# A change to a kernel

A Trainium2 kernel in raw Bass. Each change is traced through the code before it is run; then its result is given, and at the end why.

## The inputs

From the reference program:

~~~python
D_MODEL = 2048
BATCH = 1
SEQ = 256
DEPTH = 1
MIX_WIDTH = D_MODEL
DIFF_WIDTH = MIX_WIDTH // 2
MLA_WIDTH = MIX_WIDTH - DIFF_WIDTH
DIFF_HEAD_DIM = 64
DIFF_V_DIM = 2 * DIFF_HEAD_DIM
DIFF_HEADS = DIFF_WIDTH // DIFF_V_DIM
DIFF_ROT_DIM = DIFF_HEAD_DIM // 4
ROPE_THETA = 500000.0
LAMBDA_INIT_STD = 0.1
MLA_V_DIM = 128
MLA_HEADS = MLA_WIDTH // MLA_V_DIM
MLA_NOPE_DIM = 128
MLA_ROPE_DIM = 64
MLA_ROPE_THETA = 10000.0
Q_LORA_RANK = D_MODEL // 4
KV_LORA_RANK = D_MODEL // 8
D_FF = 4 * D_MODEL
Q_BLOCK = 128
NORM_EPS = 1e-6
N_MOD = 6
DIFF_Q_COLS = DIFF_HEADS * 2 * DIFF_HEAD_DIM
DIFF_K_COLS = DIFF_HEADS * 2 * DIFF_HEAD_DIM
DIFF_V_COLS = DIFF_HEADS * DIFF_V_DIM
IN_COLS = DIFF_Q_COLS + DIFF_K_COLS + DIFF_V_COLS + Q_LORA_RANK + KV_LORA_RANK + MLA_ROPE_DIM
HEAD_DIM = 128
MOBA_HEADS = 8
MOBA_BLOCK = 256
MOBA_TOPK = 3
DSA_HEADS = 8
IDX_HEADS = 16
IDX_DIM = 64
DSA_TOPK_MAX = 256
D_FF_2 = 4 * D_MODEL
ROPE_THETA_2 = 10000.0
Q_CHUNK = 32
RMS_EPS = 1e-6
def setup_inputs(seed=0):
    out = dict(first_inputs(seed))
    for name, value in second_inputs(seed + 1).items():
        if name != "x":
            out[name + "_2"] = value
    return out
def setup_inputs(seed=0):
    import zlib
    import numpy as np
    out = dict(_drawn_inputs(seed))
    spreads = {}
    factors = {'g_norm_mix': 5.476,
     'lambda_q1': 3.966,
     'lambda_k1': 5.527,
     'lambda_q2': 8.0,
     'lambda_k2': 8.0,
     'g_diff_sub': 4.765,
     'g_q_a': 8.0,
     'g_kv_a': 6.742,
     'g_norm_ffn': 2.827,
     'g_pre_mix_2': 2.905,
     'g_post_mix_2': 16.339,
     'g_pre_ffn_2': 49.662,
     'g_post_ffn_2': 89.151}
    for name, (base, spread) in spreads.items():
        noise = np.random.default_rng([zlib.crc32(name.encode()), seed]).standard_normal(out[name].shape)
        drawn = base * np.exp(spread * noise) if base else spread * noise
        out[name] = __import__('jax').numpy.asarray(drawn.astype(out[name].dtype))
    for name, factor in factors.items():
        out[name] = (out[name] * factor).astype(out[name].dtype)
    return out
~~~

## The kernel

This version passes the check below. Parts that the changes do not touch are left out, as marked.

~~~python
from contextlib import ExitStack
import numpy as np
import concourse.bass as bass
from concourse import mybir
ALU = mybir.AluOpType
ACT = mybir.ActivationFunctionType
AX = mybir.AxisListType
F32 = mybir.dt.float32
F32R = mybir.dt.float32r
I32 = mybir.dt.int32
P = 128
D = 2048
S = 256
# ... lines 14 to 31 left out
NC = 512
CHUNK = CK * NC
# ... lines 34 to 51 left out
def constants():
# ... lines 53 to 74 left out
    parts = [("ident", np.eye(P)), ("ones", np.ones((P, P))), ("turn64", turn(64, 32)),
# ... lines 76 to 83 left out
    return np.ascontiguousarray(np.concatenate([m for _, m in parts], 1).astype(np.float32)), at
# ... lines 85 to 97 left out
def build(nc, A, out, at):
# ... lines 99 to 108 left out
    with ctx:
# ... lines 110 to 121 left out
        consts = sb("consts_sb", [P, at["inv_d"][1]])
# ... lines 123 to 137 left out
        ps = ctx.enter_context(nc.psum_tensor("ps", [P, 8, 512], F32))
        def const(name):
            a, b = at[name]
            return consts[:, a:b]
        ident, ones = const("ident"), const("ones")
# ... lines 143 to 150 left out
        mod_rows = work[:, 2, NC:2 * NC]
# ... lines 152 to 182 left out
        ada_used, acc_cleared, seg_reduced, mod_ready = (sem(n) for n in ("ada_used", "acc_cleared", "seg_reduced", "mod_ready"))
# ... lines 184 to 258 left out
        norm_at = {name: i for i, (name, _) in enumerate(NORMS)}
        block = ctx.enter_context(nc.Block())
        @block.sync
        def _(sp):
            def load(dst, src):
                sp.dma_start(dst, src).then_inc(consts_landed, 16)
            load(consts[:, :], A["consts"])
# ... lines 266 to 313 left out
            def slot(n, width=NC):
                return raw[n % RAW][:, 0:CK * width].rearrange("p (t n) -> p t n", n=width)
            def groups(n0, d, w, col, per, t0=0):
                for u in range(2):
                    for c in range(per):
                        n = n0 + u * per + c
                        chunk(n, d, (slot(n), w[:, bass.ds(t0 + CK * c, CK), bass.ds(col + u * NC, NC)]))
            def loop(phase, w, col, pairs, per=FULL):
                n0 = first[phase][0]
                with sp.Fori(0, pairs) as i:
                    groups(n0, i * (2 * per), w, i * (2 * NC) + col, per)
            w = tiled["w_in"]
            for pair in range(2):
                groups(2 * FULL * pair, 0, w, 2 * pair * NC, FULL)
            groups(first["v1"][0], 0, w, 4 * NC, FULL)
            for c in range(FULL):
                n = first["qlat"][0] + c
                chunk(n, 0, (slot(n), w[:, CK * c:CK * c + CK, 6 * NC:7 * NC]))
            for c in range(FULL):
                n = first["kvlat"][0] + c
                rows = w[:, CK * c:CK * c + CK, 7 * NC:7 * NC + 320]
# ... lines 335 to 343 left out
            for c in range(4):
                n = first["kvb"][0] + c
                chunk(n, 0, (slot(n), tiled["w_kv_b"][:, :, c * NC:(c + 1) * NC]))
            for p, (g, q, c) in enumerate(OUT1):
                n = first["out1"][0] + p
                chunk(n, 0, (slot(n), tiled["w_out"][:, CK * c:CK * c + CK, q * NC:(q + 1) * NC]))
                if 2 <= p < 2 * KT - 4:
                    scale_half(p + 4)
            def feed_forward(phase, w1, w2):
                n0 = first[phase][0]
                with sp.Fori(0, QUARTERS) as q:
                    with sp.Fori(0, 2) as i:
                        groups(n0, q * (8 * FULL) + i * (2 * FULL), w1, q * D + i * (2 * NC), FULL)
                    with sp.Fori(0, 2) as i:
                        groups(n0 + 4 * FULL, q * (8 * FULL) + i * (2 * FULL), w2, i * (2 * NC), FULL, q * KT)
# ... lines 359 to 361 left out
            groups(first["v2a"][0], 0, w, 4 * NC, FULL)
            groups(first["qi2"][0], 0, w, 12 * NC, FULL)
            for c in range(FULL):
                n = first["ki2"][0] + c
                rows = w[:, CK * c:CK * c + CK, 14 * NC:14 * NC + 80]
                chunk(n, 0, (slot(n, 144)[:, :, IDX_DIM:144], rows), (slot(n, 144)[:, :, 0:IDX_DIM], rows[:, :, 0:IDX_DIM]))
            loop("qk2b", w, 6 * NC, 2)
            groups(first["v2b"][0], 0, w, 10 * NC, FULL)
            loop("gates", w, 14 * NC + 80, 4)
# ... lines 371 to 374 left out
            for q in range(4):
                sp.wait_ge(y_copied, QT * (q + 1))
                sp.dma_start(out[0][:, q * NC:(q + 1) * NC].rearrange("(t p) n -> p t n", p=P), out_tok[:, :, q * NC:(q + 1) * NC])\
# ... lines 378 to 381 left out
        def _(pool):
# ... lines 383 to 437 left out
        def _(act):
# ... lines 439 to 481 left out
            def warm_root():
                nc.scalar.activation(work[:, 6, 1000:1002], ones[:, 0:2], ACT.Sqrt)
# ... lines 484 to 534 left out
            act.wait_ge(mod_ready, 2)
# ... lines 536 to 644 left out
            act.wait_ge(mod_ready, 5)
# ... lines 646 to 664 left out
            act.wait_ge(mod_ready, 8)
# ... lines 666 to 698 left out
            act.wait_ge(mod_ready, 11)
# ... lines 700 to 707 left out
        def _(dve):
# ... lines 709 to 732 left out
            def finish_row(seg):
                dve.wait_ge(seg_reduced, seg + 1)
                b = VEC["b_ada"] + seg * KT
                V.tensor_tensor(mods[:, seg * KT:(seg + 1) * KT].rearrange("p (j c) -> p j c", c=4),
                                ps[:, 7, :].rearrange("p (c j n) -> p n j c", c=4, j=4)[:, 0],
                                vecs[:, b:b + KT].rearrange("p (j c) -> p j c", c=4), ALU.add).then_inc(mod_ready, 1)
            def finish(seg):
                dve.wait_ge(seg_reduced, seg + 1)
                b = VEC["b_ada"] + seg * KT
                V.tensor_tensor(mods[:, seg * KT:(seg + 1) * KT], ps[:, 5 + seg % 3, 0:KT], vecs[:, b:b + KT], ALU.add).then_inc(mod_ready, 1)
# ... lines 743 to 809 left out
            def root(name, bank=4):
                dve.wait_ge(sum_spread, norm_at[name] + 1)
                inverse_root(ps[:, bank, 0:S], 1.0 / (norm_tiles[name] * P), rstd, rstd2, root_tmp)
# ... lines 813 to 862 left out
            def rope(x, cos, sin, bank=4):
                k, n = ropes[0], x.shape[1]
                ropes[0] += 1
                rot = ps[:, bank:bank + (n + 1) // 2, :].rearrange("p b (j n) -> p (b j) n", n=S)[:, 0:n, :]
# ... lines 867 to 914 left out
            dve.wait_ge(mod_ready, 2)
# ... lines 916 to 952 left out
            group(n0, g0, out=values(vtok(DV)[:, :, 0:NC]), after=diff_step(0, {1: rope_keys(0), 3: rope_keys(1)}))
            group(n0 + FULL, g0 + 1, out=values(vtok(DV)[:, :, NC:2 * NC]), after=diff_step(1, {3: lambda: finish_row(2)}))
# ... lines 955 to 1082 left out
            def third_sum():
                add_squares("ffn", 2)
                dve.wait_ge(mod_ready, 5)
# ... lines 1086 to 1101 left out
            dve.wait_ge(mod_ready, 5)
# ... lines 1103 to 1131 left out
            dve.wait_ge(mod_ready, 8)
# ... lines 1133 to 1174 left out
            def rotated_groups(phase, phase_v, q0, v0, m0, start=None, batches=lambda g: {}, after={}):
# ... lines 1176 to 1180 left out
                for u in range(2):
                    group(n0 + FULL * u, g0 + u, out=values(vtok(v0)[:, :, u * NC:(u + 1) * NC]), batches=batches(4 + u),
# ... lines 1183 to 1240 left out
            def post(name, bank, k):
# ... lines 1242 to 1245 left out
                for q in range(4):
                    tile = slice(4 * q, 4 * q + 4)
                    link(V.tensor_tensor(y[:, tile, :], y[:, tile, :], spread(ps[:, bank, 0:S], 4), ALU.mult))
# ... lines 1249 to 1256 left out
            dve.wait_ge(mod_ready, 11)
# ... lines 1258 to 1271 left out
            def last_segment():
                finish(11)
                dve.wait_ge(mod_ready, 12)
# ... lines 1275 to 1281 left out
        def _(pe):
            M = nc.tensor.matmul
# ... lines 1284 to 1286 left out
            def product(h, l, right, out, start, stop):
                M(out, h, right[:, 0:S], start=start, stop=False)
                M(out, h, right[:, S:2 * S], start=False, stop=False)
                return M(out, l, right[:, 0:S], start=False, stop=stop)
            def group(n, g, per=FULL, d=0, dg=0, src=acts, tile0=0, width=NC, places=(0, 1, 2, 3), fresh=None, middle=None, batches={},
# ... lines 1292 to 1318 left out
            def value_product(out, k, hw, lw, start, stop):
                for t in range(QT):
                    xh, xl = acts[:, k, t * P:(t + 1) * P], acts[:, k, S + t * P:S + (t + 1) * P]
                    M(out(t), xh, hw, start=start, stop=False)
                    M(out(t), xh, lw, start=False, stop=False)
                    last = M(out(t), xl, hw, start=False, stop=stop)
                return last
            def value_group(n, g, middle=None, batches={}, pairs=False, after={}):
                free(g)
                for c in range(FULL):
                    slot = (n + c) % SPLIT
                    pe.wait_ge(lo_ready, n + c + 1)
                    h = hi[slot][:, :].rearrange("p (t n) -> p t n", n=NC)
                    l = lo[slot][:, :].rearrange("p (t n) -> p t n", n=NC)
# ... lines 1333 to 1350 left out
            def turn(matrix, x, g, bank=4):
# ... lines 1352 to 1356 left out
                for b in range(0, n, 2):
                    m = min(2, n - b)
                    last = M(ps[:, bank + b // 2, 0:m * S], const(matrix), x[:, b:b + m, :], start=True, stop=True)
                last.then_inc(turned, 1)
            def reduce_segment(seg, acc):
                pe.wait_ge(ada_used, ADA * KT * (seg + 1))
                if seg >= 3:
                    pe.wait_ge(mod_ready, seg - 2)
                for t in range(KT):
                    last = M(ps[:, 5 + seg % 3, t:t + 1], ada_acc(acc)[:, t * P:(t + 1) * P], ones[:, 0:1], start=True, stop=True)
                last.then_inc(seg_reduced, 1)
            def spread_sum(name, bank=4):
# ... lines 1369 to 1374 left out
                for j in range(tiles):
                    last = M(ps[:, bank, 0:S], ones, sq_sum[:, j, :], start=j == 0, stop=j == tiles - 1)
# ... lines 1377 to 1379 left out
            for k, rows in enumerate(VEC_ROWS):
                m = sum(r for _, r in rows)
# ... lines 1382 to 1385 left out
            M(ps[:, 1, 0:S], ones[0:1, :], pos_f, start=True, stop=True).then_inc(pos_spread, 1)
            pe.wait_ge(lam_row, 1)
            M(ps[:, 2, 0:1], ones[0:1, :], lam_work[0:1, 133:134], start=True, stop=True).then_inc(lam_spread, 1)
# ... lines 1389 to 1399 left out
            for s in range(2):
                for k in range(KT):
                    n = KT * s + k
                    pe.wait_ge(start_landed[n % START], 16 * (n // START + 1))
                    for j in range(4):
                        last = M(ps[32 * j:32 * j + 32, 5 + s, :], silu_wide[:, k, :], start_ring[n % START][:, j * NC:(j + 1) * NC],
# ... lines 1406 to 1409 left out
            def turn_rows(seg):
                pe.wait_ge(rows_copied, seg + 1)
                if seg:
                    pe.wait_ge(mod_ready, seg)
# ... lines 1414 to 1416 left out
            def pair(p):
# ... lines 1418 to 1421 left out
                for j in range(4):
                    last = M(ps[32 * j:32 * j + 32, 6, :], silu_wide[:, k, :],
                             pair_tiles[p % 2][j // 2][:, (j % 2) * NC:(j % 2 + 1) * NC], start=k == 0, stop=k == KT - 1)
# ... lines 1425 to 1430 left out
            def diff_scores(i, t):
# ... lines 1432 to 1437 left out
                for j in range(4):
                    r, tile = slice(DIFF_DH * (j % 2), DIFF_DH * (j % 2 + 1)), 2 * i + j // 2
                    last = M(ps[:, 4 + j % 2, (j // 2) * S:(j // 2 + 1) * S], proj[r, DQ + tile, t * P:(t + 1) * P], proj[r, DK + tile, :],
# ... lines 1441 to 1448 left out
            def diff_values(i):
                pe.wait_ge(pT_ready, 2 * i + 2)
                pe.wait_ge(group_out, first["v1"][1] + 1 + i // 2)
                for j in range(2):
                    for kt in range(QT):
                        last = M(ps[:, 7, j * S:(j + 1) * S], vtok(DV)[:, kt, (2 * i + j) * P:(2 * i + j + 1) * P], diff_pT[:, kt, j, :],
# ... lines 1455 to 1484 left out
            value_group(n0 + FULL, g0 + 1, pairs=True, after=diff_step(1, {2: rows_2}, (mod_ready, 3)))
# ... lines 1486 to 1493 left out
            def head_sums():
                for h in range(2):
                    pe.wait_ge(dn_sq, h + 1)
                    for c in range(HEADS * QT // 2):
                        at = h * HEADS * QT // 2 + c
                        last = M(ps[:, 4, at:at + 1], work[:, h, c * P:(c + 1) * P], ones[:, 0:1], start=True, stop=True)
# ... lines 1500 to 1503 left out
            def head_spread():
                pe.wait_ge(mod_ready, 4)
                pe.wait_ge(roped, 6)
                for h in range(2):
                    pe.wait_ge(dn_diagonal, h + 1)
                    for b in range(2):
                        last = M(ps[:, 4 + 2 * h + b, :], ones, work[:, 2 + h, b * 512:(b + 1) * 512], start=True, stop=True)
# ... lines 1511 to 1518 left out
            for c in range(4):
# ... lines 1520 to 1528 left out
                for q in range(QT):
                    o = out[:, 2 + q, :].rearrange("p (h n) -> p h n", n=P)
                    for t in range(2):
                        xh, xl = acts[:, 12 + t, q * P:(q + 1) * P], acts[:, 12 + t, S + q * P:S + (q + 1) * P]
                        M(o, xh, h[:, t, :, 1, :], start=t == 0, stop=False)
                        M(o, xh, l[:, t, :, 1, :], start=False, stop=False)
                        last = M(o, xl, h[:, t, :, 1, :], start=False, stop=t == 1)
# ... lines 1536 to 1540 left out
            def mla_scores(i, t):
                b = mla_banks(i, t)
                for j in range(4):
                    o = b[:, j % 2, (j // 2) * S:(j // 2 + 1) * S]
                    r = slice(MLA_ROPE * (j % 2), MLA_ROPE * (j % 2 + 1))
                    M(o, proj[:, QN + 4 * i + j, t * P:(t + 1) * P], proj[:, KN + 4 * i + j, :], start=True, stop=False)
                    last = M(o, proj[r, QR + 2 * i + j // 2, t * P:(t + 1) * P], proj[r, KPE, :], start=False, stop=True)
# ... lines 1548 to 1555 left out
            def mla_values(i):
                pe.wait_ge(pT_ready, MLA0 + 2 * i + 2)
                o = mla_out(i)
                for j in range(4):
                    for kt in range(QT):
                        last = M(o[:, j, :], vtok(VM)[:, kt, (4 * i + j) * P:(4 * i + j + 1) * P], pT[:, kt, j, :],
                                 start=kt == 0, stop=kt == QT - 1)
                last.then_inc(pv_done, 1)
            def second_scores():
                mla_values(0)
                pe.wait_ge(group_out, first["out1"][1])
                mla_scores(1, 0)
            def second_tokens():
                pe.wait_ge(o_split, 2)
                mla_scores(1, 1)
            pe.wait_ge(roped, 7)
            pe.wait_ge(group_out, first["kvb"][1] + 2)
            pe.wait_ge(dn_normed, 2)
            mla_scores(0, 0)
            mla_scores(0, 1)
            hooks = {28: lambda: reduce_segment(4, 0), 3: lambda: mla_turn(0, 0), 4: lambda: mla_turn(0, 1), 6: second_scores, 9: second_tokens, 10: lambda: mla_turn(1, 0),
                     12: lambda: mla_turn(1, 1), 13: lambda: mla_values(1)}
            n0, g0 = first["out1"]
            split_ready = {0: 1, 16: 2, 18: 3}
            for p, (g, q, c) in enumerate(OUT1):
                if p == out1_first[g]:
                    free(g0 + g)
                if p in split_ready:
                    pe.wait_ge(o_split, split_ready[p])
                pe.wait_ge(lo_ready, n0 + p + 1)
                slot = (n0 + p) % SPLIT
                h = hi[slot][:, :].rearrange("p (t n) -> p t n", n=NC)
                l = lo[slot][:, :].rearrange("p (t n) -> p t n", n=NC)
                out = out_banks(g0 + g)
                for t in range(CK):
                    k = CK * c + t
                    for j in range(4):
                        js = slice(j * P, (j + 1) * P)
                        last = product(h[:, t, js], l[:, t, js], acts[:, k, :], out[:, j, :], p == out1_first[g] and t == 0 and j % 2 == 0,
                                       p == out1_last[g] and t == CK - 1 and j % 2 == 1)
                last.then_inc(weights_used, 1)
                if p in hooks:
                    hooks[p]()
            def step_scores(i, t):
                if i == 0:
                    pe.wait_ge(x_updated, 4)
                    pe.wait_ge(shift_roped, 8 + 2 + 1)
                    pe.wait_ge(ix_relu, BATCHES)
                    if t:
                        pe.wait_ge(mod_ready, 10)
                elif t:
                    pe.wait_ge(o_stored, 4 + i)
                b = step_banks(i, t)
                for j in range(4):
                    last = M(b[:, j % 2, (j // 2) * S:(j // 2 + 1) * S], proj[:, QUERY[i] + j, t * P:(t + 1) * P], proj[:, KEYS[i] + j, :],
                             start=True, stop=True)
                last.then_inc(scored, 1)
            def step_turn(i, t):
                pe.wait_ge(probs_ready, 2 * (STEP0 + i) + t + 1)
                b = step_banks(i, t)
                for kt in range(QT):
                    for j in range(4):
                        last = nc.tensor.transpose(b[:, kt, j * P:(j + 1) * P], scores[t][:, PLACE[j], kt * P:(kt + 1) * P], ident)
                last.then_inc(p_turned, 1)
            def step_values(i):
                pe.wait_ge(pT_ready, 2 * (STEP0 + i) + 2)
                pe.wait_ge(group_out, first["gates"][1])
                o, v = step_out(i), vtok((MV, SV)[i // 2])
                for j in range(4):
                    for kt in range(QT):
                        h = 4 * (i % 2) + j
                        last = M(o[:, j, :], v[:, kt, h * P:(h + 1) * P], pT[:, kt, j, :], start=kt == 0, stop=kt == QT - 1)
                last.then_inc(pv_done, 1)
            def step_hooks(i):
                def at_0():
                    if i == 0:
                        reduce_segment(9, 1)
                    step_scores(i, 0)
                return [{0: at_0, 2: lambda: step_scores(i, 1), 7: lambda: step_turn(i, 0)},
                        {0: lambda: step_turn(i, 1), 3: lambda: step_values(i)}]
            def stats(buf, begin, end, width=1, tile0=0):
                for j in range(4):
                    for t in range(QT):
                        right = ones[:, 0:1] if width == 1 else pair_cols[:, tile0 + j, :]
# ... lines 1640 to 1645 stand in the diff
                pe.wait_ge(sq_ready, piece0[name] + 4)
                stats(sq_piece[1], False, True).then_inc(stat_ready, 1)
            def piece_stats(name, q, width=1):
                pe.wait_ge(sq_ready, piece0[name] + q + 1)
                stats(stat_piece[q], q == 0, q == 3, width, 4 * q).then_inc(stat_read, 1)
            spreads = [0]
            def spread_root(out):
# ... lines 1653 to 1660 stand in the diff
                        group(n0 + FULL * u, g0 + u, FULL, dq * (8 * FULL) + i * (2 * FULL), dq * 8 + i * 2, fresh=fresh if u == 0 else None)
                with pe.Fori(0, 2) as i:
                    for u in range(2):
                        group(n0 + (4 + u) * FULL, g0 + 4 + u, FULL, dq * (8 * FULL) + i * (2 * FULL), dq * 8 + i * 2, src=f_acts,
                              fresh={KT - 4: (group_out, dq * 8 + (g0 + 4))} if u == 0 else None)
            def feed_forward(phase, name, after):
                n0, g0 = first[phase]
                with pe.Fori(0, QUARTERS - 1) as q:
                    quarter(n0, g0, q, normed_pieces(name))
                if phase == "ff1":
                    for seg in (5, 6, 7):
                        reduce_segment(seg, seg - 5)
                e = QUARTERS - 1
                n0, g0 = n0 + 8 * FULL * e, g0 + 8 * e
                with pe.Fori(0, 2) as i:
                    for u in range(2):
                        group(n0 + FULL * u, g0 + u, FULL, i * (2 * FULL), i * 2)
# ... lines 1678 to 1686 stand in the diff
                    pe.wait_ge(wi_copied, 1)
                else:
                    pe.wait_ge(ix_relu, b)
                for j in range(4):
                    h = h0 + j
                    r = slice(IDX_DIM * (h % 2), IDX_DIM * (h % 2 + 1))
                    last = M(ps[:, 6 + j % 2, (j // 2) * S:(j // 2 + 1) * S], proj[r, QI + h // 2, t * P:(t + 1) * P], tables[r, 3, :],
                             start=True, stop=True)
                last.then_inc(ix_scored, 1)
            def rotated_groups(phase, phase_v, q0, fresh=None, start=None, batches=lambda g: {}, after={}):
                n0, g0 = first[phase]
                for g in range(4):
                    group(n0 + FULL * g, g0 + g, fresh=fresh if g == 0 else None, batches=batches(g), after=after if g == 0 else {},
                          middle=None if g else start)
                n1, g1 = first[phase_v]
                for u in range(2):
                    value_group(n1 + FULL * u, g1 + u, batches=batches(4 + u))
            rotated_groups("qk2a", "v2a", MQ, normed_pieces("premix"), after={2: lambda: reduce_segment(8, 0)})
            n0, g0 = first["qi2"]
            for u in range(2):
                group(n0 + FULL * u, g0 + u)
            n0, g0 = first["ki2"]
            group(n0, g0, width=P + IDX_HEADS, places=(0, 2))
            def start_index():
                pe.wait_ge(group_out, first["ki2"][1] + 1)
                for t in range(QT):
                    last = nc.tensor.transpose(ps[:, 6, t * IDX_HEADS:(t + 1) * IDX_HEADS], tables[0:IDX_HEADS, 2, t * P:(t + 1) * P],
                                               ident[0:IDX_HEADS, 0:IDX_HEADS])
                last.then_inc(wi_turned, 1)
            rotated_groups("qk2b", "v2b", SQ, None, start_index, index_batches)
            n0, g0 = first["gates"]
            for g in range(2 * STEPS):
                group(n0 + g * FULL, g0 + g, after=step_hooks(g // 2)[g % 2])
# ... lines 1720 to 1734 stand in the diff
                    for j in range(4):
                        last = nc.tensor.transpose(ps[:, 4 * t + q, j * P:(j + 1) * P], xT[:, 4 * q + j, t * P:(t + 1) * P], ident)
                    last.then_inc(y_turned, 1)
_INS = ["x", "c", "positions", "w_ada", "b_ada", "g_norm_mix", "w_in", "lambda_q1", "lambda_k1", "lambda_q2", "lambda_k2",
        "g_diff_sub", "g_q_a", "w_q_b", "g_kv_a", "w_kv_b", "w_out", "g_norm_ffn", "w_ff1", "w_ff2", "g_final", "c_2",
        "w_ada_2", "b_ada_2", "g_pre_mix_2", "g_post_mix_2", "w_in_2", "w_moba_out_2", "w_dsa_out_2", "w_o_2",
        "g_pre_ffn_2", "g_post_ffn_2", "w_ff1_2", "w_ff2_2"]
def kernel(**inputs):
    import concourse.bacc as bacc
    from concourse.bass_utils import run_bass_kernel_spmd
    nc = bacc.Bacc("TRN2", target_bir_lowering=False, num_devices=1)
    arrays, aps = {}, {}
    table, at = constants()
    given = {name: np.ascontiguousarray(inputs[name]) for name in _INS}
    given["consts"] = table
    for name, a in given.items():
        arrays[f"in_{name}"] = a
        aps[name] = nc.dram_tensor(f"in_{name}", a.shape, mybir.dt.from_np(a.dtype), kind="ExternalInput").ap()
    out = nc.dram_tensor("out", (1, S, D), F32, kind="ExternalOutput").ap()
    build(nc, aps, out, at)
    r = run_bass_kernel_spmd(nc, [arrays], core_ids=[0])
    return r.results[0]["out"]
~~~

## The check

Each version is built for the chip and then run in the instruction-level simulator with its race detector on. The run must end, and the outputs must be finite and agree with the reference within bounds. A version can fail by a data race, a semaphore race, a deadlock, NaN or inf, wrong values, a read of memory that it has not written, or a refusal by the build. The simulator fills memory that was never written with NaN and refuses most reads of bytes that still belong to an earlier tile. The race detector takes semaphore waits and drains, with what follows from them, as order. Queue order serves between TensorE's matmuls and transposes, except in the row-tile case below; on another engine it does not order a compute instruction's write after an earlier compute instruction's read, whatever the distance. It also counts as data races, when nothing orders them, two engines on one PSUM bank and 32-partition quadrant, reads included; two matmuls from different row tiles of one tiling mode into one bank and quadrant; and two Pool instructions in which different Q7 cores both read or both write the same 16 partitions, the cores being counted from each operand's start partition. A wait on an engine's compute instruction covers its earlier compute instructions. Most reads of SBUF or PSUM bytes last written under another tensor's name are refused, padding included.

## Change 1, to the kernel above

~~~diff
--- before.py
+++ after.py
@@ -1640,6 +1640,9 @@
                         last = M(ps[:, 4, t * width:(t + 1) * width], buf[:, j, t * P:(t + 1) * P], right,
                                  start=begin and j == 0 and t == 0, stop=end and j == 3 and t == QT - 1)
                 return last
+            def stay_warm(bank, n):
+                for _ in range(n):
+                    M(ps[:, bank, :], ones, consts[:, 0:NC], start=True, stop=True)
             def added_stats(name):
                 pe.wait_ge(sq_added, adds0[name] + 2)
                 stats(sq_sum, True, False)
@@ -1653,8 +1656,11 @@
                 spreads[0] += 1
                 pe.wait_ge(rs_diagonal, spreads[0])
                 M(out, ones, diagonal.rearrange("p t n -> p (t n)"), start=True, stop=True).then_inc(rs_spread, 1)
+            stay_warm(6, 2)
             added_stats("ffn")
+            stay_warm(6, 1)
             spread_root(ps[:, 5, 0:S])
+            stay_warm(6, 3)
             def quarter(n0, g0, dq, fresh=None, last=False):
                 with pe.Fori(0, 2) as i:
                     for u in range(2):
@@ -1678,9 +1684,13 @@
                 for q in range(4):
                     group(n0 + (4 + q) * FULL, g0 + 4 + q, src=f_acts, fresh={KT - 4: (group_out, g0 + 4)} if q == 0 else None, after=after(q))
             feed_forward("ff1", "ffn", lambda q: {4: lambda: piece_stats("final", q - 1, 2)} if q else {})
+            pe.wait_ge(mod_ready, 8)
+            stay_warm(6, 4)
             piece_stats("final", 3, 2)
+            stay_warm(6, 3)
             spread_root(ps[:, 5, 0:S])
             spread_root(ps[:, 4, 0:S])
+            stay_warm(6, 1)
             def index_batch(b):
                 t, h0 = b // 4, 4 * (b % 4)
                 if b == 0:
@@ -1720,15 +1730,26 @@
             loop("moba", 2, HALF, fresh={0: (o_split, 4), 4: (o_split, 5)})
             loop("dsa", 2, HALF, 8, fresh={0: (o_split, 6), 4: (o_split, 7)})
             loop("o2", 2, fresh={4 * q: (o_split, 8 + q) for q in range(4)})
+            pe.wait_ge(mod_ready, 10)
+            stay_warm(7, 4)
             added_stats("post")
+            stay_warm(7, 1)
             spread_root(ps[:, 5, 0:S])
             reduce_segment(10, 2)
             for q in range(4):
                 piece_stats("preffn", q)
+                if q < 3:
+                    stay_warm(7, 1)
+            stay_warm(7, 1)
             spread_root(ps[:, 5, S:2 * S])
+            stay_warm(7, 3)
             feed_forward("ff2", "preffn", lambda q: {} if q else {3: lambda: reduce_segment(11, 0)})
+            pe.wait_ge(mod_ready, 12)
+            stay_warm(6, 2)
             added_stats("postffn")
+            stay_warm(6, 1)
             spread_root(ps[:, 7, 0:S])
+            stay_warm(6, 2)
             for q in range(4):
                 pe.wait_ge(x_updated, 8 + q + 1)
                 for t in range(QT):
~~~

### Trace

1. The diff, in order.
 - Hunk 1 defines `stay_warm(bank, n)`: n matmuls, stationary `ones`, moving `consts[:, 0:NC]`, output `ps[:, bank, :]`, with no wait and no increment.
 - Hunk 2, after the out1 loop: `stay_warm(6, 2)`, then (6, 1) after `added_stats("ffn")` and (6, 3) after `spread_root(ps[:, 5, 0:S])`.
 - Hunk 3, after ff1: `pe.wait_ge(mod_ready, 8)`, then bank 6 four, three and one times around the "final" statistics.
 - Hunk 4, after o2: `pe.wait_ge(mod_ready, 10)`, then bank 7 around "post" and "preffn". After ff2: `pe.wait_ge(mod_ready, 12)`, then bank 6 around "postffn".

2. Legality of the matmul. `ones` is a [128, 128] F32 slice and the moving operand is [128, 512] F32. The output is 512 fp32 values, 2048 bytes, exactly one bank. The Trainium skill's PSUM page limits a matmul output to one bank, and this fits. The same operand types serve in `M(ps[:, bank, 0:S], ones, sq_sum[:, j, :], ...)`. The visible parts begin with ident, ones and turn64, 128 columns each if turn64 is 128 wide; more parts stand in omitted lines. `mod_rows` and the others do not help, so the full width of `consts_sb` cannot be formed. The bytes come from `load(consts[:, :], A["consts"])`, long landed by the time `ones` has been used for the sums.

3. Does `start=True` destroy an open accumulation? It clears the bits of the named bank only. The statistics accumulate in bank 4: `stats` writes `ps[:, 4, ...]` with `start=begin and j == 0 and t == 0`. In hunk 4 the warm matmuls come between `piece_stats("preffn", 0..2)` calls, while the bank 4 group is open, but they write bank 7. Bank 4's bits remain. That suspicion closes.

4. Semaphores. The new waits are on `mod_ready`, which `finish` and `finish_row` raise by one on each segment. Can the wait for 8 be met? Segments 5, 6 and 7 are issued inside `feed_forward("ff1", ...)` by `reduce_segment(seg, seg - 5)`, before the wait. Vector itself has `dve.wait_ge(mod_ready, 8)`. For 10, segment 9 is issued in `step_hooks` at i == 0, and `step_scores(0, 1)` already has `pe.wait_ge(mod_ready, 10)`. For 12, segment 11 is issued in ff2's `after` for q == 0, and `last_segment` runs `finish(11)` and `dve.wait_ge(mod_ready, 12)`. Where Vector places `last_segment` is left out. If it stood behind a result PE produces only after the new wait, a deadlock would follow; the printed lines show no such dependence. The threshold at each site is the count of segments reduced so far.

5. Which banks do the segments use? `reduce_segment` writes `ps[:, 5 + seg % 3, t:t + 1]`, t = 0..15. Segment 4 gives bank 6, 5 bank 7, 6 bank 5, 7 bank 6, 8 bank 7, 9 bank 5, 10 bank 6, 11 bank 7. The reader is Vector: `finish` reads `ps[:, 5 + seg % 3, 0:KT]` after `seg_reduced >= seg + 1`, and its completion raises `mod_ready` to seg + 1.

6. Hunk 3: bank 6's last segment is 7, read by `finish(7)`, which brings `mod_ready` to 8. The wait for 8 precedes the four matmuls, so the read is complete. Hunk 4's first part: bank 7 held segment 8, whose read is covered by 9, hence by 10. The step outputs come before the moba, dsa and o2 work, which is preceded by the `o_split` conditions on the loops. After `reduce_segment(10, 2)` the warm writes go to bank 7, not bank 6. `reduce_segment(11, 0)` later overwrites bank 7 on the same engine. The ff2 site: segment 10 in bank 6 needs 11, and the wait is for 12. Each of these segment reads closes by its added wait.

7. Hunk 2 has no such wait. Segment 4 is reduced by the hook `28: lambda: reduce_segment(4, 0)` in the out1 loop, into bank 6, columns 0 to 15. What stands between it and `stay_warm(6, 2)`? With CK = 2 (kvb takes two tiles in each chunk) and FULL = 8, OUT1 has 32 entries. The remaining trips are p = 29, 30 and 31. Their visible waits are `pe.wait_ge(lo_ready, n0 + p + 1)`, plus `free` only if a group begins there; `split_ready` has only 0, 16 and 18, and no hook stands at 29 to 31. Then come function definitions, which issue nothing, and the two matmuls.

8. Could a wait inside `added_stats("ffn")` close it? Its `pe.wait_ge(sq_added, adds0[name] + 2)` is issued after `stay_warm(6, 2)`, so it covers only the later warm matmuls at best. Could the `reduce_segment(4, 0)` guard? It waits `mod_ready >= 2`, for segment 1, the previous owner of bank 6. The next `reduce_segment` into bank 6 is segment 7, and it waits for `mod_ready` 5, which is the count that releases segment 4. That is the very order missing here.

9. Could `lo_ready` imply that `finish(4)` ended? That holds only if the same engine splits the weights and has `finish(4)` ahead of chunk 31's split. Those lines are left out. The splits are meant to run up to SPLIT chunks ahead of PE, while `finish(4)` cannot start before PE passes p = 28, so such an ordering is not evident. No printed line supplies it.

10. The effect on the memory. Vector reads `ps[:, 6, 0:16]` while TensorE writes all 512 columns of bank 6 on all four quadrants. The Trainium skill's PSUM page says two engines on one bank and quadrant at once collide, and nothing arbitrates. If the read is late, the shift or scale of the "ffn" norm would also take column sums of constants instead of the segment. The check reports the unordered pair first, whatever the timing gives.

11. Weighing. The later sites carry waits that match their segments, and the open accumulation in bank 4 is untouched. The first site's two matmuls into bank 6 stand unordered against Vector's `finish(4)` read by every printed line, unless an omitted split order covers it. The forecast is a data race on PSUM bank 6 at `stay_warm(6, 2)` before `added_stats("ffn")`.

Verdict before the run: it fails with a data race (chance of passing: 30 in 100).

### Result

The version failed with a data race.

~~~text
PsumBankConflict: PSUM bank conflict (core 0): PE WRITE(ps) and the earlier DVE READ(ps) both use PSUM bank 6, partitions 0-31, and nothing orders them: the earlier instruction is DVE instruction #400 and engine PE is only synchronized with DVE instructions through #393.
Prior Instruction I-5638 : DVE TensorTensor wait:S[seg_reduced]>=5 out=[dt.float32@mods_set+64:[[192, 128], [1, 16]]] in=[dt.float32@ps_set+3072:[[4096, 128], [1, 16]], dt.float32@vecs_set+215:[[343, 128], [1, 16]]] op=AluOpType.add  update:S[mod_ready]++1
Current Instruction I-11543 :  PE Matmult out=[dt.float32@ps_set+3072:[[4096, 128], [1, 512]]] in=[dt.float32@consts_sb_set:[[2050, 128], [1, 512]], dt.float32@consts_sb_set+128:[[2050, 128], [1, 128]]] start_tensor_calc=True stop_tensor_calc=True tile_size=(128, 128) tile_position=(0, 0) 
~~~

## Trying a fix

Step 7 found this fault. DVE #400 is `finish(4)`, waiting `seg_reduced` >= 5; I-11543 is a `stay_warm(6, 2)` matmul, with PE synchronized only through #393. The repair must wait for `mod_ready` 5 before that call, which later waits in `added_stats` cannot replace.

~~~diff
--- before.py
+++ after.py
@@ -1657,4 +1657,5 @@
                 pe.wait_ge(rs_diagonal, spreads[0])
                 M(out, ones, diagonal.rearrange("p t n -> p (t n)"), start=True, stop=True).then_inc(rs_spread, 1)
+            pe.wait_ge(mod_ready, 5)
             stay_warm(6, 2)
             added_stats("ffn")
~~~

The fifth increment of `mod_ready` comes from the completion of `finish(4)`, so all warm writes to bank 6 follow its read. Segment 4 is reduced before the wait, and `third_sum` on Vector also waits for 5, so a deadlock is unlikely. The remaining risk is a second conflict, hidden until now, at the bank 7 calls after o2 or around `mod_ready` 12, whose Vector counterparts are partly left out. Chance of passing: 87 in 100.

The patched version passed the check.

The pass confirms that waiting for `mod_ready` 5 orders the warm writes after the `finish(4)` read; the patched version was not run on a chip. The patch cures the fault and keeps every `stay_warm` call. The missing order between that read and the warm matmuls was the fault itself. The feared second conflict and deadlock did not appear, though no run tested the later hunks alone. The printed lines show no other place to mend. The word "must" before the run was too strong: warm matmuls into a bank that no other engine still uses would also have met the rule.

## Why change 1 failed

Two engines may not use one PSUM bank and quadrant unless something orders them. The check states this rule, and the Trainium skill's PSUM page says that accesses which meet there raise `PSUM_COLLISION` and that a colliding reader mostly gets wrong data. On a chip the fault would therefore show where the two meet in time, and also, as step 10 says, if the read is late; this was not run. Before the change, the next printed write to that bank was the reduction of segment 7, which carries its own wait for the reader.

The trace in hindsight. The forecast was right. Steps 7 and 8 decided it. One remark in step 8 is false: segment 1 was not the previous owner of bank 6, since `head_spread`, which waits for `mod_ready` 4, writes `ps[:, 4 + 2 * h + b, :]`, bank 6 at h = 1 and b = 0; the verdict does not rest on it. Step 9 rested on left-out split lines and left open whether `lo_ready` could cover the read; the result settles that it does not. Its "only if the same engine" is too narrow: a split on another engine that had first waited for `mod_ready` 5 would carry the order as well, and `act.wait_ge(mod_ready, 5)` shows that such a wait exists on Scalar. Step 4's worry about where `last_segment` stands, and step 2's unknown table width, are settled too: the message prints a row of 2050 columns, enough for 512, and the patched version ran to its end. Step 6's words on the step banks also leaned on left-out lines.

To carry over. When filler matmuls are added to a PSUM bank, find the last read or write of that bank and its quadrants on each other engine, and check that TensorE is ordered after it before the first filler. A wait on that instruction, on a later compute instruction of the same engine, or on something that follows from it will do; a wait issued after the filler will not. Later accesses by other engines must in turn be ordered after the filler.
